# A change to a kernel

A Trainium2 kernel in raw Bass. Each change is traced through the code before it is run; then its result is given, and at the end why.

## The inputs

From the reference program:

~~~python
D_MODEL = 1024
BATCH = 1
SEQ = 256
DEPTH = 2
CHUNK = 64
Q_BLOCK = 128
N_MIXERS = 2
DIFF_HEADS = 8
DIFF_HEAD_DIM = D_MODEL // (2 * DIFF_HEADS)
SB_HEADS = 16
SB_HEAD_DIM = D_MODEL // SB_HEADS
N_GROUPS = 4
EXPERTS_PER_GROUP = 8
N_EXPERTS = N_GROUPS * EXPERTS_PER_GROUP
TOP_K = 2
EXPERT_HIDDEN = D_MODEL // 2
MOE_BLOCK = 128
RMS_EPS = 1e-6
SUBLN_EPS = 1e-5
CTX_LEN = 256
GRID_W = 64
F_GROUPS = 4
F_GROUP_DIM = D_MODEL // 16
F_WIDTH = F_GROUPS * F_GROUP_DIM
G_HEADS = 4
G_HEAD_DIM = D_MODEL // 16
G_WIDTH = G_HEADS * G_HEAD_DIM
CHUNK_2 = 128
A_HEADS = 8
A_NOPE = D_MODEL // 16
A_ROPE = D_MODEL // 32
A_V = D_MODEL // 16
A_QK = A_NOPE + A_ROPE
A_WIDTH = A_HEADS * A_V
Q_LORA = D_MODEL // 4
KV_LORA = D_MODEL // 8
MIX_WIDTH = F_WIDTH + G_WIDTH + A_WIDTH
IN_WIDTH = 2 * F_WIDTH + 3 * G_WIDTH + Q_LORA + KV_LORA + A_ROPE + A_WIDTH
ROPE_BASE = 10000.0
EPS = 1e-6
_drawn_inputs = setup_inputs
def setup_inputs(seed=0):
    out = dict(first_inputs(seed))
    for name, value in second_inputs(seed + 1).items():
        if name != "x":
            out[name + "_2"] = value
    return out
def setup_inputs(seed=0):
    import zlib
    import numpy as np
    out = dict(_drawn_inputs(seed))
    spreads = {}
    factors = {'norm1_g': 4.693,
     'norm2_g': 3.53,
     'diff_lambda_k1': 8.0,
     'diff_lambda_q2': 8.0,
     'diff_subln_g': 5.337,
     'router_group_b': 7.454,
     'router_expert_b': 5.4,
     'final_norm_g': 2.733,
     'ctx_2': 6.105,
     'b_mod_2': 6.091,
     'norm_g_2': 7.726,
     'g_ln_g_2': 8.0,
     'g_bs_2': 8.0,
     'q_a_g_2': 8.0,
     'w_uq_2': 2.834,
     'kv_a_g_2': 8.0,
     'q_norm_g_2': 8.0,
     'k_norm_g_2': 8.0}
    for name, (base, spread) in spreads.items():
        noise = np.random.default_rng([zlib.crc32(name.encode()), seed]).standard_normal(out[name].shape)
        drawn = base * np.exp(spread * noise) if base else spread * noise
        out[name] = __import__('jax').numpy.asarray(drawn.astype(out[name].dtype))
    for name, factor in factors.items():
        out[name] = (out[name] * factor).astype(out[name].dtype)
    return out
~~~

## The kernel

This version passes the check below. Parts that the changes do not touch are left out, as marked.

~~~python
from collections import namedtuple
from contextlib import ExitStack
import concourse.bass as bass
import numpy as np
from concourse import mybir
F32 = mybir.dt.float32
I32 = mybir.dt.int32
ALU = mybir.AluOpType
ACT = mybir.ActivationFunctionType
AX = mybir.AxisListType
P = 128
D = 1024
S = 256
TT = S // P
KT = D // P
HEADS_D = 8
HEADS_S = 16
HD = 64
NG, NE = 4, 8
NX = NG * NE
FH = 512
FK = FH // P
RING = 6
KEPT = 1
SLOT = KT * 512
NBIG = -1e30
A_HEADS, A_QK, A_NOPE, A_ROPE, A_V = 8, 96, 64, 32, 64
# ... lines 28 to 48 left out
CONST_COLS = (("ident", P), ("suffix", P), ("minus", P), ("ones", P), ("before", P), ("iota", P), ("iota_over", P), ("iota_end", SLOTS),
              ("dist0", P), ("dist1", S), ("strict", 3 * P), ("prio4", NG), ("prio8", NE), ("ebase", NX))
CONST_W = sum(w for _, w in CONST_COLS)
# ... lines 52 to 54 left out
def constants():
# ... lines 56 to 64 left out
    first = np.concatenate([np.asarray(parts[n], np.float32) for n, _ in CONST_COLS], 1)
# ... lines 66 to 80 left out
class Chain:
    def __init__(self, eng, sem):
        self.eng, self.sem, self.n = eng, sem, 0
    def __call__(self, ins):
        self.n += 1
        ins.then_inc(self.sem, 1)
        self.eng.wait_ge(self.sem, self.n)
def build(nc, a, out):
    ctx = ExitStack()
    sb = lambda name, shape, dt=F32: ctx.enter_context(nc.sbuf_tensor(name, shape, dt))
    sems = {}
    def sem(name):
        if name not in sems:
            sems[name] = ctx.enter_context(nc.semaphore(name))
        return sems[name]
    with ctx:
        program(nc, a, out, sb, sem, ctx)
def program(nc, a, out, sb, sem, ctx):
    ring = sb("ring", [P, RING, SLOT])
    cst = sb("cst", [P, CONST_W])
# ... lines 101 to 107 left out
    bank = [psum[:, i, :] for i in range(8)]
# ... lines 109 to 115 left out
    ident = C["ident"]
# ... lines 117 to 132 left out
    line = rows[:, 4, 512:1024]
# ... lines 134 to 150 left out
    def line_rows(k, n, c):
        return rows[32 * k + c:32 * (k + n - 1) + c + 1:32, 4, 512:1024]
    cond = small[:, 0:24].rearrange("p (c t) -> p c t", c=3)
# ... lines 154 to 157 left out
    col_set = [[small[:, at_ + 8 * k:at_ + 8 * k + 8] for k in range(3)] for at_ in (488, 368, 392, 416, 440, 464)]
# ... lines 159 to 161 left out
    hT = carve(KT, S)
# ... lines 163 to 175 left out
    lqk = carve(4, HD)
    o_sq = hf_[:, 4 * S:8 * S].rearrange("p (u e) -> p u e", u=8)
    sub_col = small[:, 96:97]
# ... lines 179 to 226 left out
    rt_free = y_turn_at + TT * D + S + cut.at
# ... lines 228 to 234 left out
    loads = ["diff_w_in"] * 6 + ["diff_w_out"] * 2, ["sb_w_in"] * 6 + ["sb_w_out"] * 2
    EARLY = (2, 1)
    Y0_AT = (4, 5, 6, 7, 8)
    L_BASE = [4, 12 + 3 * NX - EARLY[0]]
    M_BASE = [12, 20 + 3 * NX - EARLY[0]]
    def expert_item(l, e, j):
        return M_BASE[l] + 3 * e - min(e, EARLY[l]) + j + l * sum(at_ <= e for at_ in Y0_AT)
    def y0_item(k):
        return M_BASE[1] + 3 * Y0_AT[k] - EARLY[1] + k
    def early_down(l, e):
        if e:
# ... lines 246 to 252 stand in the diff
    SPLIT_AT = 7
    SPLIT = expert_item(1, SPLIT_AT, 0)
    def gu_bank(l, e):
        return bank[0 if l or e >= TAIL else e % 2]
    def down_bank(l, e):
        return 5 + (0 if l and e < TAIL else e % 2)
    def slot(n):
        return n % RING if n < SPLIT else (n - SPLIT) % (RING - KEPT)
    def turn_of(n):
        return sum(slot(m) == slot(n) for m in range(n))
    def loaded(eng, n):
        eng.wait_ge(sem(f"loaded{slot(n)}"), 16 * (turn_of(n) + (slot(n) >= 4)))
    def free(n):
# ... lines 266 to 273 stand in the diff
    TURN = ((4, 5, 6, 3), (4, 5, 6, 0))
    def pair_half(n0, t, half):
        lo, hi = sorted((slot(n0), slot(n0 + 1)))
        c = t * 512 + half * S
        return ring[:, lo:hi + 1:hi - lo, c:c + S]
    block = ctx.enter_context(nc.Block())
    SECTIONS = {"f": (0, 512), "gv": (512, 512), "gq": (1024, 512), "kv": (1536, 160), "a": (1696, 512)}
    ORDER = (("kv", "gq", "gv", "f", "a"), ("kv", "gq", "f", "gv", "a"), ("kv",), ("kv", "gq", "f", "gv", "a"))
    Y0_BANKS = (4, 7)
    class Cut2:
        def __init__(self, first, count):
            self.room, self.at = ring[:, first:first + count, :].rearrange("p r n -> p (r n)"), 0
# ... lines 286 to 330 left out
    space_y = Space(
        hT=turned_y.rearrange("p (t s) -> p t s", t=KT), q=rows[:, 0:2, :].rearrange("p a b -> p (a b)").rearrange("p (h s) -> p h s", h=A_HEADS),
# ... lines 333 to 338 left out
    space_x = Space(
        hT=h_x, q=q_x, cqT=cq_x, w_fm=w_fm, w_gs=w_gs, tok=[heads(scratch[:, 768 * k:768 * k + 768]) for k in range(2)], sqr=heads(scratch[:, 1536:2304]),
# ... lines 341 to 379 left out
    def bank_taken(eng, f):
        if f >= 2:
# ... lines 382 to 384 left out
            eng.wait_ge(sem(name), nth(name, p, n + 1))
# ... lines 386 to 395 left out
    def section(p, s_):
        w = SECTIONS[s_][1]
        at_ = WEIGHTS2.index((p, s_)) % 2 if p else slot(y0_item(ORDER[0].index(s_)))
# ... lines 399 to 421 left out
    def mix_weights(eng, p, name):
        eng.dma_start(space(p).w_fm, a["w_fmix_2"][p // 2].rearrange("(c p) n -> p c n", p=P)).then_inc(sem(name), 16)
        eng.dma_start(space(p).w_gs, a["g_ws_2"][p // 2].rearrange("h p q -> p h q")).then_inc(sem(name), 16)
    def small_weights(eng, l, name):
        put = lambda dst, src, s_: eng.dma_start(dst, src).then_inc(sem(s_), 16)
# ... lines 427 to 430 left out
        for t_, src in ((qa_g, "q_a_g_2"), (kva_g, "kv_a_g_2"), (qn_g, "q_norm_g_2"), (kn_g, "k_norm_g_2"),
                         (ln_g, "g_ln_g_2")):
            put(t_, a[src][l:l + 1, :].to_broadcast((P, a[src].shape[1])), name)
    def small_in(eng, p):
        eng.wait_ge(*((sem("small_in"), 192), (sem("small_x"), 32), (sem("pool_weights"), 128 + 160))[min(p, 2)])
# ... lines 436 to 438 left out
    def sp_second(sp):
        last = expert_item(1, NX - 1, 2)
        sp.wait_ge(free(last), turn_of(last) + 1)
        for r, (p, what) in enumerate(WEIGHTS2):
            if r >= 2:
                sp.wait_ge(*weights_used(r - 2))
            if isinstance(what, str):
                w, src = SECTIONS[what][1], w_in_part(p // 2, what)
            else:
                w, src = 512, a["w_out_2"][p // 2][:, what * 512:(what + 1) * 512].rearrange("(t p) n -> p t n", t=KT)
# ... lines 449 to 498 left out
    def gain2(dve, link, p):
        dve.wait_ge(sem("rows2_in"), 48 * (p + 1))
        if p % 2:
            gain, _, g_ = col_set[4 + p // 2]
# ... lines 503 to 520 left out
    def keep_warm(b, n):
        for _ in range(n):
            nc.tensor.matmul(bank[b][:, 0:S], ident, cst[:, 5 * P:7 * P], start=True, stop=True, skip_group_check=True)
    def turn_stream(pe, p, ts, banks, spare=0, idle=(0, 0)):
        for i in range(TT):
            keep_warm(spare, idle[i])
            pe.wait_ge(sem("h2"), nth("h2", p, i + 1))
            for t in ts:
                dst = bank[banks[(t - ts[0]) // 2]][:, (t % 2 * TT + i) * P:(t % 2 * TT + i + 1) * P]
                src = h2[p % 2][:, i, :]
# ... lines 531 to 533 left out
    def take_turned(act, copy, p, ts, banks):
        for t in ts[::2]:
            act.wait_ge(sem("h2T_mm"), nth("h2T_mm", p, t // 2 + 1))
            if p % 2:
                gain, shift, _ = col_set[4 + p // 2]
# ... lines 539 to 543 left out
    def fill_mm(mm, p, n, halves, b):
        s_, i = fills(p)[n]
# ... lines 546 to 557 left out
    def take_fill(act, link, copy, p, n, b):
        s_, i = fills(p)[n]
        act.wait_ge(sem("in_mm"), nth("in_mm", p, n + 1))
        c0, w = SECTIONS[s_]
        src = bank[b]
# ... lines 563 to 566 left out
        elif s_ in ("f", "gq"):
# ... lines 568 to 574 left out
        V = nc.vector
# ... lines 576 to 596 left out
    def c_norm(dve, link, p):
        V = nc.vector
# ... lines 599 to 601 left out
        part = rsc[:, 4 * s + (2 if p == 2 else 0):4 * s + 4]
# ... lines 603 to 616 left out
    def v_squares(dve, link, p):
        V = nc.vector
        g_, m_, r_ = v_views(p)
# ... lines 620 to 628 left out
    def v_root(act, p):
        part = lr[:, 8 * (p % 2):8 * (p % 2) + 8]
        act.wait_ge(sem("v_ss"), nth("v_ss", p, 1))
        nc.scalar.activation(part, part, ACT.Sqrt, scale=1.0 / HD, bias=small[:, 40:41]).then_inc(sem("v_rms"), 1)
    def v_norm(dve, link, p):
        V = nc.vector
        g_, _, r_ = v_views(p)
# ... lines 636 to 640 left out
    def act_steps(act, link, copy):
# ... lines 642 to 650 left out
        def take_unit(p, n):
            k, i = units(p)[n]
            t_ = space(p).tok[n % 2]
# ... lines 654 to 766 left out
    def dve_steps(dve, link):
        V = nc.vector
        def unit_squares(p, n):
            t_, sqr = space(p).tok[n % 2], space(p).sqr
# ... lines 771 to 774 left out
        def unit_norm(p, n):
            k, i = units(p)[n]
            t_ = space(p).tok[n % 2]
# ... lines 778 to 800 left out
        def spatial_gate(p):
            g_ = proj[p % 2]
            dve.wait_ge(sem("sg_mm"), nth("sg_mm", p, 1))
            for hd in range(4):
                u_ = g_[:, :, 512 + hd * HD:512 + (hd + 1) * HD]
                src = bank[space(p).sg][:, hd * P:(hd + 1) * P].rearrange("p (t e) -> p t e", t=TT)
# ... lines 807 to 845 left out
        V = nc.vector
# ... lines 847 to 912 left out
    def pe_steps(pe, mm):
        T = nc.tensor
# ... lines 915 to 1052 left out
    def pe_second(pe, mm):
        T = nc.tensor
        turn_c, unit_mm, unit_turn, front, attention = pe_steps(pe, mm)
        def in_half(p, n):
            f, first = n // 2, n % 2 == 0
# ... lines 1058 to 1063 left out
        def out_half(p, n):
            f, first = n // 2, n % 2 == 0
# ... lines 1066 to 1103 left out
        for n, js in enumerate(X1_IN):
# ... lines 1105 to 1115 left out
    def _(sp):
        def room(n):
            if n >= RING:
                sp.wait_ge(free(n), turn_of(n))
        def weight(l, n):
            room(L_BASE[l] + n)
            if l == 0 and n == 6:
                sp.wait_ge(sem("ada_used"), KT * 2 - 3)
            W = a[loads[l][n]][0]
            if n < 6:
# ... lines 1126 to 1141 stand in the diff
            sp.wait_ge(sem("ada_used"), KT * (LAST0, LAST1)[l])
            for e in range(EARLY[l]):
                w = a["expert_w_down"][l, e].rearrange("(t p) n -> p t n", p=P)
                if e:
                    sp.dma_start(work[:, 4096:6144].rearrange("p (t n) -> p t n", t=2), w[:, 0:2, :]).then_inc(sem("first_in1"), 16)
                    sp.dma_start(rows[:, 0:2, :], w[:, 2:4, :]).then_inc(sem("first_in1"), 16)
                else:
                    sp.dma_start(work[:, 2048 * l:2048 * l + 4096].rearrange("p (t n) -> p t n", t=FK), w).then_inc(sem("first_in0"), 16)
        def pieces(l, e, n0, pair):
            count, gate_at = (2, 6) if e < NX - 1 else (4, 2)
            for j in range(2):
                room(n0 + j)
            for q in range(count):
                for j, name in enumerate(pair):
                    w = a[name][l, e].rearrange("(p t) n -> p t n", p=P)
                    ts = slice(KT // count * q, KT // count * (q + 1))
                    done = sem(f"loaded{slot(n0 + j)}") if q == count - 1 else sem(f"first_in{gate_at + q}")
                    sp.dma_start(wslot(n0 + j, KT, 512)[:, ts, :], w[:, ts, :]).then_inc(done, 16)
            room(n0 + 2)
            w = a["expert_w_down"][l, e].rearrange("(t p) n -> p t n", p=P)
            for q in range(2):
                done = sem(f"loaded{slot(n0 + 2)}") if q else sem(f"first_in{(7, 5)[e - NX + 2]}")
                sp.dma_start(wdown(n0 + 2)[:, 2 * q:2 * q + 2, :], w[:, 2 * q:2 * q + 2, :]).then_inc(done, 16)
        def expert(l, e):
            if l and e in Y0_AT:
                k = Y0_AT.index(e)
                n, s_ = y0_item(k), ORDER[0][k]
                room(n)
                sp.dma_start(section(0, s_), w_in_part(0, s_)).then_inc(sem(f"loaded{slot(n)}"), 16)
# ... lines 1171 to 1175 left out
            for j, name in enumerate(pair):
                early(l, n0 + j)
                room(n0 + j)
                sp.dma_start(wslot(n0 + j, KT, 512), a[name][l, e].rearrange("(p t) n -> p t n", p=P)).then_inc(
                    sem(f"loaded{slot(n0 + j)}"), 16)
# ... lines 1181 to 1184 left out
            sp.dma_start(wdown(n0 + 2), a["expert_w_down"][l, e].rearrange("(t p) n -> p t n", p=P)).then_inc(
                sem(f"loaded{slot(n0 + 2)}"), 16)
        def overflow(l):
            last = expert_item(l, TAIL - 1, 2)
            for n in range(last - RING + l * KEPT + 1, last + 1):
                sp.wait_ge(free(n), turn_of(n) + 1)
            for e in range(NX):
                if e:
                    sp.wait_ge(sem(f"over_pe{l}"), 5 * NOVER * e)
                for n, name in enumerate(("expert_w_gate", "expert_w_up")):
                    sp.dma_start(wslot(n, KT, 512), a[name][l, e].rearrange("(p t) n -> p t n", p=P)).then_inc(sem(f"over_in{l}"), 16)
                sp.dma_start(wdown(2), a["expert_w_down"][l, e].rearrange("(t p) n -> p t n", p=P)).then_inc(sem(f"over_in{l}"), 16)
            sp.wait_ge(sem(f"over_pe{l}"), 5 * NOVER * NX)
        for l in range(2):
            for n in range(8):
                weight(l, n)
            if l == 0:
                sp.wait_ge(sem("ada_used"), KT * 3)
            for e in range(NX):
                if e == TAIL:
                    sp.wait_ge(sem("cnt"), EACH["cnt"] * l + 1)
# ... lines 1206 to 1211 left out
    def _(pool):
        def row_load(i, src, s_):
            pool.dma_start(rows[:, i, :], src).then_inc(sem(s_), 16)
        def ada_load(i):
# ... lines 1216 to 1218 left out
            for k, n, which, c in runs(g):
                src = a["ada_w"][which] if which < 2 else a["w_mod_2"][which - 2]
                pool.dma_start(ada_in[:, i % 3, 512 * k:512 * (k + n)],
                               src[:, c * 512:(c + n) * 512].rearrange("(p t) n -> p t n", t=KT)[:, t, :]).then_inc(sem(f"ada_in{i % 3}"), 16)
        def ada_bias(g):
            for c in conds_of(g):
                for k, n, which, c0 in runs(g):
                    src = a["ada_b"][which:which + 1] if which < 2 else a["b_mod_2"][which - 2:which - 1]
                    pool.dma_start(line_rows(k, n, c - conds_of(g)[0]),
                                   src[:, c0 * 512:(c0 + n) * 512].rearrange("a (k n) -> (a k) n", k=n)).then_inc(sem("ada_bias"), 16)
        def ada_store(g):
            pool.wait_ge(sem("ada_row"), g)
            for c in conds_of(g):
                for k, n, which, c0 in runs(g):
                    at_ = which * 6 * D if which < 2 else 12 * D + ((c - 1) * 2 + which - 2) * 3 * D
                    dst = modf[:, at_ + c0 * 512:at_ + (c0 + n) * 512].rearrange("o (k n) -> (o k) n", k=n)
                    pool.dma_start(dst, line_rows(k, n, c - conds_of(g)[0])).then_inc(sem("ada_out"), 16)
        def stored(g):
            pool.wait_ge(sem("ada_out"), line_count(g))
        def norm_load(n):
            l, half = n // 2, n % 2
            r = 6 * l + 3 * half
            pool.wait_ge(sem("h_done"), TT * n)
            for dst, src in zip(col_set[n], (mod[r + 1:r + 2, :], mod[r:r + 1, :], a["norm2_g" if half else "norm1_g"][l:l + 1, :])):
                pool.dma_start(dst, src.rearrange("a (p t) -> p (a t)", p=P)).then_inc(sem("norm_in"), 16)
        def gate2_load(l):
# ... lines 1245 to 1247 left out
            for k in range(2):
                pool.dma_start(gate2[k * SLOTS:(k + 1) * SLOTS, :], mod[r:r + 1, k * FH:(k + 1) * FH].to_broadcast(
                    (SLOTS, FH))).then_inc(sem("gate2_in"), 16)
        def router_load(l):
            pool.dma_start(r_w[:, :, 0:NG], a["router_group_w"][l].rearrange("(p t) n -> p t n", t=KT)).then_inc(sem("pool_weights"), 16)
            pool.dma_start(r_w[:, :, NG:], a["router_expert_w"][l].rearrange("(p t) n -> p t n", t=KT)).then_inc(sem("pool_weights"), 16)
            pool.dma_start(r_b[:, 0:NG], a["router_group_b"][l:l + 1, :].to_broadcast((P, NG))).then_inc(sem("pool_weights"), 16)
# ... lines 1255 to 1266 stand in the diff
                ada_load(i)
                g = i // 8
                if g > LAST0 * l and i % 8 == 2:
                    ada_store(g)
                if g > LAST0 * l and i % 8 == 4:
                    stored(g)
                    ada_bias(g + 1)
                    if g in (1, 5):
                        row_load(2, mod[6 * l + 2:6 * l + 3, :].to_broadcast((P, D)), "gate1_in")
                    if g in (2, 6):
                        norm_load(2 * l + 1)
# ... lines 1278 to 1283 stand in the diff
            if l == 0:
                ada_store(LAST0)
                stored(LAST0)
                norm_load(2)
                ada_bias(LAST0 + 1)
            else:
# ... lines 1290 to 1293 left out
                for n in range(SPLIT - RING, SPLIT):
                    if slot(n) >= RING - KEPT:
                        pool.wait_ge(free(n), turn_of(n) + 1)
# ... lines 1297 to 1303 left out
            if l:
                row_load(2, a["final_norm_g"].rearrange("(a n) -> a n", a=1).to_broadcast((P, D)), "norm_in")
# ... lines 1306 to 1339 left out
    def _(act):
        link = Chain(act, sem("act_step"))
        copy = lambda o_, i_: nc.scalar.activation(o_, i_, ACT.Copy)
        def square_norm(n):
            for t in range(TT):
                if n:
                    act.wait_ge(sem("x_done" if t else "x_half"), n)
                else:
                    act.wait_ge(sem("x_in"), 16)
                link(nc.scalar.activation(h[:, t, :], x[:, t, :], ACT.Square, accum_out=ss[:, t:t + 1]))
                act.wait_ge(sem("eps"), 1)
# ... lines 1351 to 1362 stand in the diff
            for t in range(TT):
                nc.scalar.activation(h[:, t, :].rearrange("p (k c) -> p k c", k=KT), x[:, t, :].rearrange("p (c k) -> p k c", k=KT),
                                     ACT.Copy, scale=rstd[:, t:t + 1]).then_inc(sem("h_done"), 1)
        def take_qkv(l):
            for i in range(12):
                act.wait_ge(sem("qkv_mm"), EACH["qkv_mm"] * l + i + 1)
                src = bank[i % 4][:]
                if i < 8:
                    dst = (qT, kT)[i // 4][:, 2 * (i % 4):2 * (i % 4) + 2, :]
                    ins = nc.scalar.activation(dst, src.rearrange("p (c s) -> p c s", c=2), ACT.Copy,
                                               scale=HD ** -0.5 if i < 4 else 1.0)
                else:
                    ins = copy(v[:, (i - 8) // 2, (i % 2) * 512:(i % 2 + 1) * 512], src)
# ... lines 1376 to 1397 left out
        def take_oT(l):
            for j in range(4):
                act.wait_ge(sem("oT_mm"), j + 1)
                nc.scalar.activation(oT[:, 2 * j:2 * j + 2, :], bank[j][:].rearrange("p (t s) -> p t s", t=2), ACT.Copy,
                                     scale=sub_col).then_inc(sem("oT"), 1)
        def take_gathered(l, c, b):
            act.wait_ge(sem("gat_mm"), EACH["gat_mm"] * l + c + 1)
            gain, shift, _ = col_set[2 * l + 1]
# ... lines 1406 to 1415 left out
        def overflow(l):
            o_pe, o_act_done = sem(f"over_pe{l}"), sem(f"over_act{l}")
            for step in range(NX * NOVER):
                act.wait_ge(o_pe, 5 * step + 1)
                copy(o_selT.rearrange("p t n -> p (t n)"), bank[2][:, 0:S]).then_inc(o_act_done, 1)
                gain, shift, _ = col_set[2 * l + 1]
# ... lines 1422 to 1429 left out
        def experts(l):
# ... lines 1431 to 1434 left out
            for e in range(NX):
# ... lines 1436 to 1447 left out
                if l and e in Y0_AT:
# ... lines 1449 to 1451 left out
                    act.sem_inc(free(y0_item(k)), 1)
# ... lines 1453 to 1457 left out
                act.sem_inc(free(n0), 1)
                act.sem_inc(free(n0 + 1), 1)
# ... lines 1460 to 1473 left out
        nc.scalar.activation(cond, cond, ACT.Silu).then_inc(sem("cond"), 1)
# ... lines 1475 to 1506 left out
    def _(dve):
        link = Chain(dve, sem("dve_step"))
        V = nc.vector
        def ada_take(g):
            dve.wait_ge(sem("ada_used"), KT * g)
            dve.wait_ge(sem("ada_bias"), line_count(g))
            V.tensor_tensor(line, bank[7], line, ALU.add).then_inc(sem("ada_row"), 1)
        def diag(n, t):
            dve.wait_ge(sem("rms"), TT * n + t + 1)
            link(V.reciprocal(rstd[:, t:t + 1], ss[:, t:t + 1]))
            V.tensor_scalar(h[:, t, :], x[:, t, :], rstd[:, t:t + 1], None, ALU.mult).then_inc(sem("h_done"), 1)
        def gain_cols(n):
            gain, _, g_ = col_set[n]
            dve.wait_ge(sem("norm_in"), 48 * n)
            link(V.scalar_tensor_tensor(gain, gain, 1.0, g_, ALU.add, ALU.mult))
        def ada_sum(g):
            for t in range(KT):
                i = KT * (g - 1) + t
                now, before = ada_in[:, i % 3, :], ada_in[:, (i - 1) % 3, :]
                dve.wait_ge(sem(f"ada_in{i % 3}"), in_count(i))
                if t:
                    dve.wait_ge(sem("ada_used"), i)
                    ins = V.scalar_tensor_tensor(now, now, cond[:, 0, t:t + 1], before, ALU.mult, ALU.add)
                else:
# ... lines 1531 to 1549 stand in the diff
            part = kT.rearrange("p a b -> p (a b)")[:, 0:KT * (NG + NX)].rearrange("p (t n) -> p t n", t=KT)
            gain_cols(2 * l + 1)
            dve.wait_ge(sem("pool_weights"), 64 * (l + 1))
            link(V.tensor_tensor(part, r_w, of_chunk(shift), ALU.mult))
            V.tensor_reduce(kT[:, 2, 0:NG + NX], part.rearrange("p t n -> p n t"), AX.X, ALU.add).then_inc(sem("r_bias"), 1)
            link(V.tensor_tensor(r_w, r_w, of_chunk(gain), ALU.mult))
            dve.wait_ge(sem("r_bias"), 2 * l + 2)
            link(V.tensor_tensor(r_b, r_b, bank[5][:, 0:NG + NX], ALU.add))
        def update_x(n, name, scr):
# ... lines 1559 to 1567 left out
            for j in range(4):
                dve.wait_ge(sem("hT_mm"), 4 * (n + 1) + j + 1)
# ... lines 1570 to 1572 left out
                V.tensor_copy(hT[:, 2 * j:2 * j + 2, :], bank[TURN[1][j]].rearrange("p (t s) -> p t s", t=2)).then_inc(
                    sem("hT_done"), 1)
# ... lines 1575 to 1660 left out
        def choose_tail(l, i):
# ... lines 1662 to 1667 left out
            V.tensor_tensor(w_, w_, share[:, :, e:e + 1].unsqueeze(3).to_broadcast((P, TT, 2, LIST)), ALU.mult).then_inc(
# ... lines 1669 to 1747 left out
        V.memset(bank[7], 0.0).then_inc(sem("line_zero"), 1)
        link(V.memset(small[:, 40:41], 1e-6))
        V.memset(small[:, 41:42], 1e-5).then_inc(sem("eps"), 1)
        dve.wait_ge(sem("cond"), 1)
        first_norm()
        for l in range(2):
# ... lines 1754 to 1756 left out
            if l == 0:
                dve.wait_ge(sem("lam_in"), 16 * 5)
                link(V.tensor_tensor(lqk[:, 0:4:2, :], lqk[:, 0:4:2, :], lqk[:, 1:4:2, :], ALU.mult))
                V.tensor_reduce(lvec[:, 0:2], lqk[:, 0:4:2, :], AX.X, ALU.add).then_inc(sem("lam_dot"), 1)
# ... lines 1761 to 1772 left out
                for j in range(4):
                    o4 = o.rearrange("p t (h e) -> p t h e", h=HEADS_D)[:, :, 2 * j:2 * j + 2, :]
                    r4 = small[:, 80:96].rearrange("p (t h) -> p t h", t=TT)[:, :, 2 * j:2 * j + 2]
                    V.tensor_tensor(o4, o4, r4.unsqueeze(3).to_broadcast((P, TT, 2, P)), ALU.mult).then_inc(sem("sub_done"), 1)
# ... lines 1777 to 1811 left out
    def _(pe):
        T = nc.tensor
        def mm(out_, lhsT, rhs, start, stop):
            return T.matmul(out_, lhsT, rhs, start=start, stop=stop, skip_group_check=True)
        def ada_item(i):
# ... lines 1817 to 1830 stand in the diff
            ins.then_inc(sem("ada_used"), 1)
        def transpose_h(n):
            for tile in range(TT):
                if tile and n:
                    keep_warm((1, 2, 1)[n - 1], (8, 2, 8)[n - 1])
                if n % 2:
                    pe.wait_ge(sem("x_done" if tile else "x_half"), n)
                else:
                    pe.wait_ge(sem("h_done"), TT * n + tile + 1)
                for t in range(KT):
                    dst = bank[TURN[n % 2][t // 2]][:, (t % 2 * TT + tile) * P:(t % 2 * TT + tile + 1) * P]
                    src = (x if n % 2 else h)[:, tile, :]
# ... lines 1843 to 1848 stand in the diff
                n = b + (i // 2 if i < 8 else 4 + i % 2)
                if i < 10:
                    loaded(pe, n)
# ... lines 1852 to 1864 stand in the diff
                        pe.sem_inc(sem("qkv_mm"), 1)
                    else:
                        ins.then_inc(sem("qkv_mm"), 1)
                else:
                    tile = (i - 8) // 2
                    for t in range(KT):
                        ins = mm(bank[i % 4][:], hT[:, t, tile * P:(tile + 1) * P], w[:, t, :], t == 0, t == KT - 1)
                    if tile:
                        ins.then_inc(free(n), 1)
                        pe.wait_ge(free(n), turn_of(n) + 1)
# ... lines 1875 to 1879 left out
        def projection(l):
            b = L_BASE[l]
            for hf in range(2):
                loaded(pe, b + 6 + hf)
            for i in range(4):
                tile, hf = i // 2, i % 2
                w = wslot(b + 6 + hf, KT, 512)
# ... lines 1887 to 1892 left out
            for hf in range(2):
                pe.wait_ge(sem("proj_mm"), EACH["proj_mm"] * l + 4)
                pe.sem_inc(free(b + 6 + hf), 1)
# ... lines 1896 to 1940 left out
        def stick_attention():
            pe.wait_ge(sem("qkv"), 24)
            for k in range(HEADS_S + 2):
                if k < HEADS_S:
# ... lines 1945 to 1949 left out
                    mm(b[:, S:384], kT[lo:lo + HD, c, P:S], qT[lo:lo + HD, c, P:S], False, True).then_inc(sem("s_z"), 1)
# ... lines 1951 to 1957 left out
                if k >= 2:
# ... lines 1959 to 1966 left out
                    mm(b[lo:lo + HD, P:S], v[:, 1, hd], sb_a[:, j % 2, S:384], False, True).then_inc(sem("s_pv"), 1)
# ... lines 1968 to 1972 left out
        def router(l):
            pe.wait_ge(sem("pool_weights"), 64 * (l + 1))
            for tile in range(TT):
                for t in range(KT):
                    if tile == 0 and t % 2 == 0:
                        pe.wait_ge(sem("hT_done"), HT_AT[2 * l + 1] + t // 2 + 1)
# ... lines 1979 to 1991 left out
            pe.wait_ge(sem("h_done"), TT * (2 * l + 2))
# ... lines 1993 to 2007 left out
            return ins
        def gate_piece(l, e, n0):
            count, at_ = (2, 6) if e < NX - 1 else (4, 2)
            def wait(t):
                if t == KT - KT // count:
# ... lines 2013 to 2024 stand in the diff
        def turn(src):
            for j in range(2):
                ins = T.transpose(bank[2][:, j * P:(j + 1) * P], src[:, j * P:(j + 1) * P], ident)
            return ins
        def down(n, src, b, early=None, piece=None):
            w = early or [wdown(n)[:, t, :] for t in range(FK)]
            for t in range(FK):
                if piece:
                    piece(t)
                for k in range(2):
                    ins = mm(bank[b][k * SLOTS:(k + 1) * SLOTS, :], src[:, t % 2, t // 2 * SLOTS:(t // 2 + 1) * SLOTS],
                             w[t][:, k * 512:(k + 1) * 512], t == 0, t == FK - 1)
            return ins
        def overflow(l):
            o_pe, o_act_done, o_dve = (sem(f"over_{n_}{l}") for n_ in ("pe", "act", "dve"))
            pe.wait_ge(sem("out_ev"), EACH["out_ev"] * l + TAIL)
            for step in range(NX * NOVER):
# ... lines 2042 to 2044 left out
                for tile in range(TT):
                    T.transpose(bank[2][:, tile * P:(tile + 1) * P], o_sel[:, tile].rearrange("p k n -> p (k n)"), ident)
# ... lines 2047 to 2081 left out
        def experts(l):
            front, attention = pe_steps(pe, mm)[3:]
            for e in range(NX):
# ... lines 2085 to 2128 left out
                elif e < NX - 2:
                    loaded(pe, n0 + 2)
                pe.wait_ge(sem("hidT"), EACH["hidT"] * l + e + 1)
                if l and 0 < e <= TAIL:
                    pe.wait_ge(sem("out_ev"), EACH["out_ev"] * l + e)
                elif e >= 2:
                    pe.wait_ge(sem("out_ev"), EACH["out_ev"] * l + e - 1)
                ins = down(n0 + 2, hidT, down_bank(l, e), early_down(l, e) if e < EARLY[l] else None,
# ... lines 2137 to 2160 stand in the diff
                transpose_h(2)
            qkv(l)
            (diff_attention, stick_attention)[l]()
            projection(l)
            for i in (28, 29, 30) if l == 0 else (62, 63):
                ada_item(i)
# ... lines 2167 to 2170 left out
NAMES = (
    "x", "c", "norm1_g", "norm2_g", "ada_w", "ada_b", "diff_w_in", "diff_w_out", "diff_lambda_q1", "diff_lambda_k1",
    "diff_lambda_q2", "diff_lambda_k2", "diff_subln_g", "sb_w_in", "sb_w_out", "router_group_w", "router_group_b",
# ... lines 2174 to 2188 left out
~~~

## The check

Each version is built for the chip and then run in the instruction-level simulator with its race detector on. The run must end, and the outputs must be finite and agree with the reference within bounds. A version can fail by a data race, a semaphore race, a deadlock, NaN or inf, wrong values, a read of memory that it has not written, or a refusal by the build. The simulator fills memory that was never written with NaN and refuses most reads of bytes that still belong to an earlier tile.

## Change 1, to the kernel above

~~~diff
--- before.py
+++ after.py
@@ -246,7 +246,7 @@
             return [work[:, 4096:5120], work[:, 5120:6144], rows[:, 0, :], rows[:, 1, :]]
         return [work[:, 2048 * l + 1024 * t:2048 * l + 1024 * (t + 1)] for t in range(FK)]
     def early_in(eng, l, e):
-        eng.wait_ge(*((sem("first_in1"), 48) if e else (sem("first_in0"), 16 * (l + 2))))
+        eng.wait_ge(*((sem("first_in1"), 64) if e else (sem("first_in0"), 16 * (l + 3))))
     def down_done(eng, l, e):
         down = expert_item(l, e, 2)
         eng.wait_ge(*((sem("early_used"), EARLY[0] * l + e + 1) if e < EARLY[l] else (free(down), turn_of(down) + 1)))
@@ -266,8 +266,9 @@
         return sem(f"used{slot(n)}")
     def wslot(n, rows_, cols):
         return ring[:, slot(n), :].rearrange("p (t n) -> p t n", t=rows_)[:, :, 0:cols] if cols else None
-    def first_in(t):
-        return ring[:, t // 2, t % 2 * 2048:(t % 2 + 1) * 2048]
+    def first_in(a_, q):
+        return ring[:, 2 * a_ + q // 2, q % 2 * 2048:(q % 2 + 1) * 2048]
+    FIRST_TURN = (4, 5, 6, 4)
     def wdown(n):
         return ring[:, slot(n), :].rearrange("p (t n) -> p t n", t=FK)
     OVER_BANKS = (1, 3, 4, 6)
@@ -1126,16 +1127,24 @@
                 src = W[:, n * 512:(n + 1) * 512].rearrange("(p t) n -> p t n" if l else "(t p) n -> p t n", t=KT)
             else:
                 src = W[:, (n - 6) * 512:(n - 5) * 512].rearrange("(t p) n -> p t n", t=KT)
-            sp.dma_start(wslot(L_BASE[l] + n, KT, 512), src).then_inc(sem(f"loaded{slot(L_BASE[l] + n)}"), 16)
+            rest = slice(4 if l == 0 and n < 2 else 0, KT)
+            sp.dma_start(wslot(L_BASE[l] + n, KT, 512)[:, rest, :], src[:, rest, :]).then_inc(sem(f"loaded{slot(L_BASE[l] + n)}"), 16)
         for k, name in enumerate(("c", "c_2", "c_ctx_2")):
             src = a[name] if len(a[name].shape) == 2 else a[name].rearrange("(a n) -> a n", a=1)
             sp.dma_start(cond[:, k, :], src.rearrange("a (p t) -> p (a t)", p=P)).then_inc(sem("cond_in"), 16)
-        first = a["ada_w"][0][:, 0:2048].rearrange("(p t) n -> p t n", t=KT)
-        for t in range(KT):
-            sp.dma_start(first_in(t), first[:, t, :]).then_inc(sem(f"first_in{t}"), 16)
-            if t == 2:
-                sp.dma_start(cst[:], a["consts"]).then_inc(sem("consts"), 16)
-                sp.dma_start(x[:], a["x"][0].rearrange("(t p) d -> p t d", p=P)).then_inc(sem("x_in"), 16)
+        first = a["ada_w"][0][:, 0:2048].rearrange("(p t) (s a n) -> p t s a n", t=KT, s=2, a=2)
+        sp.dma_start(x[:], a["x"][0].rearrange("(t p) d -> p t d", p=P)).then_inc(sem("x_in"), 16)
+        for a_ in range(2):
+            for q in range(4):
+                for t in range(2):
+                    sp.dma_start(first_in(a_, q)[:, t * 1024:(t + 1) * 1024].rearrange("p (s n) -> p s n", s=2),
+                                 first[:, 2 * q + t, :, a_, :]).then_inc(sem(f"first_in{4 * a_ + q}"), 16)
+                if a_ == 0 and q == 1:
+                    sp.dma_start(cst[:], a["consts"]).then_inc(sem("consts"), 16)
+            if a_ == 0:
+                for n in range(2):
+                    w = a["diff_w_in"][0][:, n * 512:(n + 1) * 512].rearrange("(t p) n -> p t n", t=KT)
+                    sp.dma_start(wslot(L_BASE[0] + n, KT, 512)[:, 0:4, :], w[:, 0:4, :]).then_inc(sem("w_first"), 16)
         def early(l, n):
             if n != M_BASE[l] + RING:
                 return
@@ -1255,12 +1264,12 @@
             pool.dma_start(r_b[:, NG:NG + NX], a["router_expert_b"][l:l + 1].rearrange("a g e -> a (g e)")
                            .to_broadcast((P, NX))).then_inc(sem("pool_weights"), 16)
         pool.wait_ge(sem("line_zero"), 1)
-        pool.dma_start(line_rows(0, 4, 0), a["ada_b"][0:1, 0:2048].rearrange("a (k n) -> (a k) n", k=4)).then_inc(sem("first_bias"), 16)
-        pool.dma_start(line_rows(0, 2, 1), a["norm1_g"][0:1, :].rearrange("a (k n) -> (a k) n", k=2)).then_inc(sem("first_bias"), 16)
-        for k, name in enumerate(("diff_lambda_q1", "diff_lambda_k1", "diff_lambda_q2", "diff_lambda_k2")):
-            pool.dma_start(lqk[:, k, :], a[name][0:1, :].to_broadcast((P, HD))).then_inc(sem("lam_in"), 16)
-        pool.dma_start(sub_col, a["diff_subln_g"][0:1, :].rearrange("a p -> p a")).then_inc(sem("lam_in"), 16)
-        pool.wait_ge(sem("first_mm"), 1)
+        for s_ in range(2):
+            pool.dma_start(line_rows(2 * s_, 2, 0).rearrange("k (a j) -> k a j", a=2),
+                           a["ada_b"][0:1, s_ * D:(s_ + 1) * D].rearrange("o (a k j) -> (o k) a j", a=2, k=2)).then_inc(sem("first_bias"), 16)
+        pool.dma_start(line_rows(0, 2, 1).rearrange("k (a j) -> k a j", a=2),
+                       a["norm1_g"][0:1, :].rearrange("o (a k j) -> (o k) a j", a=2, k=2)).then_inc(sem("first_bias"), 16)
+        pool.wait_ge(sem("first_mm"), 2)
         ada_bias(1)
         for l in range(2):
             for i in range(8 * LAST0) if l == 0 else range(8 * LAST0 + 3, 8 * LAST1):
@@ -1278,6 +1287,10 @@
                         gate2_load(l)
                 if i == 2:
                     router_load(0)
+                if i == 8:
+                    for k, name in enumerate(("diff_lambda_q1", "diff_lambda_k1", "diff_lambda_q2", "diff_lambda_k2")):
+                        pool.dma_start(lqk[:, k, :], a[name][0:1, :].to_broadcast((P, HD))).then_inc(sem("lam_in"), 16)
+                    pool.dma_start(sub_col, a["diff_subln_g"][0:1, :].rearrange("a p -> p a")).then_inc(sem("lam_in"), 16)
                 if i == 8 * LAST0 + 6:
                     pool.wait_ge(sem("logits"), 1)
                     router_load(1)
@@ -1351,12 +1364,12 @@
                 nc.scalar.activation(ss[:, t:t + 1], ss[:, t:t + 1], ACT.Sqrt, scale=1.0 / D, bias=small[:, 40:41]).then_inc(sem("rms"), 1)
         def take_hT(n):
             gain, shift, _ = col_set[n]
-            if n == 0:
-                act.wait_ge(sem("first_line"), 2)
             for t in range(KT):
+                if n == 0 and t % 4 == 0:
+                    act.wait_ge(sem("first_line"), 2 + t // 2)
                 if t % 2 == 0:
                     act.wait_ge(sem("hT_mm"), 4 * n + t // 2 + 1)
-                nc.scalar.activation(hT[:, t, :], bank[TURN[0][t // 2]][:, t % 2 * S:(t % 2 + 1) * S], ACT.Identity,
+                nc.scalar.activation(hT[:, t, :], bank[(TURN[0] if n else FIRST_TURN)[t // 2]][:, t % 2 * S:(t % 2 + 1) * S], ACT.Identity,
                                      scale=gain[:, t:t + 1], bias=shift[:, t:t + 1]).then_inc(sem("hT_done"), 1)
         def scale_rows(n):
             act.wait_ge(sem("hT_done"), HT_AT[n] + 4)
@@ -1531,19 +1544,21 @@
                     ins = V.tensor_scalar(now, now, cond[:, 0, t:t + 1], None, ALU.mult)
                 ins.then_inc(sem("ada_used" if t < KT - 1 else "ada_sum"), 1)
         def first_norm():
-            dve.wait_ge(sem("consts"), 16)
             for t in range(TT):
                 diag(0, t)
-            dve.wait_ge(free(3), 1)
-            dve.wait_ge(sem("first_bias"), 32)
-            V.tensor_tensor(line, bank[7], line, ALU.add).then_inc(sem("first_line"), 1)
-            dve.wait_ge(sem("first_mm"), 1)
-            turned = bank[2].rearrange("p (i k r) -> p i k r", i=4, k=4)
-            by_row = lambda t_: t_.rearrange("p (k i) -> p i k", k=2)
-            gain, shift, g_ = col_set[0]
-            link(V.tensor_copy(by_row(g_), turned[:, :, 0:2, 1]))
-            link(V.scalar_tensor_tensor(by_row(gain), turned[:, :, 2:4, 0], 1.0, by_row(g_), ALU.add, ALU.mult))
-            V.tensor_copy(by_row(shift), turned[:, :, 0:2, 0]).then_inc(sem("first_line"), 1)
+            dve.wait_ge(sem("consts"), 16)
+            dve.wait_ge(sem("first_bias"), 48)
+            for a_ in range(2):
+                part = slice(a_ * S, (a_ + 1) * S)
+                dve.wait_ge(free(2 * a_ + 1), 1)
+                V.tensor_tensor(line[:, part], bank[7][:, part], line[:, part], ALU.add).then_inc(sem("first_line"), 1)
+                dve.wait_ge(sem("first_mm"), a_ + 1)
+                turned = bank[(3, 5)[a_]][:, 0:S].rearrange("p (i k r) -> p i k r", i=2, k=4)
+                by_row = lambda t_: t_[:, 4 * a_:4 * a_ + 4].rearrange("p (k i) -> p i k", k=2)
+                gain, shift, g_ = (by_row(t_) for t_ in col_set[0])
+                link(V.tensor_copy(g_, turned[:, :, 0:2, 1]))
+                link(V.scalar_tensor_tensor(gain, turned[:, :, 2:4, 0], 1.0, g_, ALU.add, ALU.mult))
+                V.tensor_copy(shift, turned[:, :, 0:2, 0]).then_inc(sem("first_line"), 1)
         def router_prep(l):
             gain, shift, _ = col_set[2 * l + 1]
             of_chunk = lambda c_: c_.unsqueeze(2).to_broadcast((P, KT, NG + NX))
@@ -1817,14 +1832,14 @@
             g, t, cs = group_of(i), i % KT, conds_of(group_of(i))
             if g in SUMMED:
                 pe.wait_ge(sem("ada_sum"), SUMMED.index(g) + 1)
-                pe.wait_ge(*((sem("ada_row"), g - 1) if g > 1 else (sem("first_line"), 1)))
+                pe.wait_ge(*((sem("ada_row"), g - 1) if g > 1 else (sem("first_line"), 3)))
                 for k in range(4):
                     ins = mm(bank[7][32 * k:32 * k + 1, :], C["ones"][:, 0:1], ada_in[:, i % 3, 512 * k:512 * (k + 1)], True, True)
                 ins.then_inc(sem("ada_used"), 1)
                 return
             pe.wait_ge(sem(f"ada_in{i % 3}"), in_count(i))
             if t == 0:
-                pe.wait_ge(*((sem("ada_row"), g - 1) if g > 1 else (sem("first_line"), 1)))
+                pe.wait_ge(sem("ada_row"), g - 1)
             for k in range(4):
                 ins = mm(bank[7][32 * k:32 * k + len(cs), :], cond[:, cs[0]:cs[-1] + 1, t], ada_in[:, i % 3, 512 * k:512 * (k + 1)],
                          t == 0, t == KT - 1)
@@ -1843,6 +1858,58 @@
                     ins = T.transpose(dst, src[:, t:D:KT] if n else src[:, t * P:(t + 1) * P], ident)
                     if tile and t % 2:
                         ins.then_inc(sem("hT_mm"), 1)
+        def first_product(a_, ts):
+            for t in ts:
+                if t % 2 == 0:
+                    pe.wait_ge(sem(f"first_in{4 * a_ + t // 2}"), 32)
+                for k in range(4):
+                    ins = mm(bank[7][32 * k:32 * k + 1, a_ * S:(a_ + 1) * S], cond[:, 0, t:t + 1],
+                             first_in(a_, t // 2)[:, t % 2 * 1024 + k * S:t % 2 * 1024 + (k + 1) * S], t == 0, t == KT - 1)
+                if t % 4 == 3:
+                    ins.then_inc(free(2 * a_ + t // 4), 1)
+        def first_turn(ts):
+            for t in ts:
+                for tile in range(TT):
+                    ins = T.transpose(bank[FIRST_TURN[t // 2]][:, (t % 2 * TT + tile) * P:(t % 2 * TT + tile + 1) * P],
+                                      h[:, tile, t * P:(t + 1) * P], ident)
+                if t % 2:
+                    ins.then_inc(sem("hT_mm"), 1)
+        def first_cols(a_):
+            pe.wait_ge(sem("first_line"), 2 * a_ + 1)
+            for i in range(2):
+                ins = T.transpose(bank[(3, 5)[a_]][:, i * P:(i + 1) * P], line[:, a_ * S + i * P:a_ * S + (i + 1) * P], ident)
+            ins.then_inc(sem("first_mm"), 1)
+        def qkv_part(i, ts):
+            w = wslot(L_BASE[0] + i // 2, KT, 512)
+            for c in range(2):
+                for t in ts:
+                    if i == 0 and c == 0:
+                        pe.wait_ge(sem("hT_done"), t + 1)
+                    col = (i % 2) * 256 + c * P
+                    ins = mm(bank[i][:, c * S:(c + 1) * S], w[:, t, col:col + P], hT[:, t, :], t == 0 and c == 0, t == KT - 1)
+            return ins
+        def head():
+            pe.wait_ge(sem("cond"), 1)
+            pe.wait_ge(sem("line_zero"), 1)
+            first_product(0, range(0, 4))
+            pe.wait_ge(sem("consts"), 16)
+            pe.wait_ge(sem("h_done"), TT)
+            first_turn(range(0, 6))
+            first_product(0, range(4, 6))
+            keep_warm(0, 2)
+            first_product(0, range(6, KT))
+            first_cols(0)
+            keep_warm(0, 5)
+            for i in range(4):
+                if i == 0:
+                    pe.wait_ge(sem("w_first"), 32)
+                qkv_part(i, range(0, 4))
+                if i == 0:
+                    first_turn(range(6, KT))
+                elif i == 1:
+                    first_product(1, range(0, KT))
+                elif i == 2:
+                    first_cols(1)
         def qkv(l):
             b = L_BASE[l]
             for i in range(12):
@@ -1852,13 +1919,16 @@
                 if i >= 4:
                     pe.wait_ge(sem("qkv"), EACH["qkv"] * l + i - 3)
                 w = wslot(n, KT, 512)
-                if i < 8:
+                if i < 4 and l == 0:
+                    ins = qkv_part(i, range(4, KT))
+                elif i < 8:
                     for c in range(2):
                         for t in range(KT):
                             col = (i % 2) * 256 + c * P
                             if i == 0 and c == 0:
                                 pe.wait_ge(sem("hT_done"), HT_AT[2 * l] + t + 1)
                             ins = mm(bank[i % 4][:, c * S:(c + 1) * S], w[:, t, col:col + P], hT[:, t, :], t == 0, t == KT - 1)
+                if i < 8:
                     if i % 2:
                         ins.then_inc(free(n), 1)
                         pe.wait_ge(free(n), turn_of(n) + 1)
@@ -2013,12 +2083,12 @@
                     loaded(pe, n0)
                     loaded(pe, n0 + 1)
                 elif t % (KT // count) == 0:
-                    pe.wait_ge(sem(f"first_in{at_ + t * count // KT}"), 16 + 32 * (l + 1))
+                    pe.wait_ge(sem(f"first_in{at_ + t * count // KT}"), 32 * (l + 2))
             return wait
         def down_piece(l, e, n0):
             def wait(t):
                 if t == 0:
-                    pe.wait_ge(sem(f"first_in{(7, 5)[e - NX + 2]}"), 16 + 16 * (l + 1))
+                    pe.wait_ge(sem(f"first_in{(7, 5)[e - NX + 2]}"), 16 * (l + 3))
                 if t == 2:
                     loaded(pe, n0 + 2)
             return wait
@@ -2137,24 +2207,7 @@
                            down_piece(l, e, n0) if e >= NX - 2 else None)
                 ins.then_inc(sem("early_used") if e < EARLY[l] else free(n0 + 2), 1)
             scatter(l, NX - 1)
-        pe.wait_ge(sem("consts"), 16)
-        pe.wait_ge(sem("cond"), 1)
-        pe.wait_ge(sem("line_zero"), 1)
-        for t in range(KT):
-            pe.wait_ge(sem(f"first_in{t}"), 16)
-            for k in range(4):
-                ins = mm(bank[7][32 * k:32 * k + 1, :], cond[:, 0, t:t + 1], first_in(t)[:, 512 * k:512 * (k + 1)], t == 0, t == KT - 1)
-            if t % 2:
-                ins.then_inc(free(t // 2), 1)
-            if t == 5:
-                transpose_h(0)
-            elif 1 < t < KT - 1:
-                keep_warm(0, 2)
-        pe.wait_ge(sem("first_line"), 1)
-        for i in range(4):
-            ins = T.transpose(bank[2][:, i * P:(i + 1) * P], line[:, i * P:(i + 1) * P], ident)
-        ins.then_inc(sem("first_mm"), 1)
-        keep_warm(0, 5)
+        head()
         for l in range(2):
             if l:
                 keep_warm(2, 9)
~~~

### Trace

1. Hunks, in order.
 - `early_in`: thresholds on `first_in1` and `first_in0` rise by 16.
 - `first_in(a_, q)`: new map onto ring slots 0..3; `FIRST_TURN = (4, 5, 6, 4)` names PSUM banks.
 - SP: items 4 and 5 load only chunks 4..7 under `loaded`; chunks 0..3 go under new `w_first`; `x` is loaded before the first ada weights, which come as 16 DMAs in two halves.
 - Pool: the bias is permuted into `line` (`first_bias` 48), `first_mm` wait becomes 2, lambda loads move to `i == 8`.
 - ACT `take_hT(0)`: staged `first_line` waits, new banks.
 - DVE `first_norm`: two halves, banks 7, 3, 5.
 - PE: `ada_item` waits, new `head()` and its helpers, split qkv, `gate_piece` and `down_piece` thresholds.

2. Do the `first_in` counts agree? Each of the eight semaphores now takes two DMAs, 32, where it took 16. `early_in` for e=1: 32 plus two DMAs is 64. For e=0: 32+16 = 48 = 16*(0+3), then 64 for l=1. `gate_piece`: a gate and an up DMA per layer, so 32+32(l+1) = 32(l+2). `down_piece`: 32+16(l+1) = 16(l+3). Semaphore names do not overlap: gate 6 or 2,3,4; down 7 or 5. All agree.

3. Ring bytes. `first_in(a_, q)` is slot 2a+q//2, half q%2, 2048 wide, filled by t=0,1 at 1024 each. SLOT is 4096, so a=0 fills slots 0,1 and a=1 fills 2,3. PE waits 32 at each even t, covering both DMAs. `ins.then_inc(free(2 * a_ + t // 4), 1)` at t=3 and t=7 gives used0..used3 one each, after the last read of that slot. SP's `room(6)` on slot 0 needs used0 >= 1, which follows t=3 of half 0. Items 4 and 5 occupy slots 4,5, which have no earlier tenant, so the unguarded `w_first` DMAs meet nothing. Their bytes (chunks 0..3) are disjoint from the later `rest`. `loaded` for slot 4 turn 0 is 16*(0+1), one DMA. The weight slots hold.

4. Is every weight chunk awaited? `qkv_part(0, range(0,4))` follows `w_first` 32, both DMAs; items 4 and 5 are both covered for i=0..3. The second part runs in `qkv(0)` behind `loaded(pe, n)`. Source layout for l=0 is "(t p)" in both, so chunks match `hT`'s t*128+p channels.

5. Values of the first line. Column of the source is s*1024 + a*512 + n; row k takes k*256 of (s n), so s=k//2 and the offset is (k%2)*256. Bias: row 2s+k at a*256+j comes from s*D + a*512 + k*256 + j, the same. The gain rows 1 and 33 use the same split. After transposing 128 columns i of half a, row 32k of channel a*512+(k%2)*256+i*128+p lands in `turned[:, i, k, 0]`. `by_row` puts it at column 4a+2(k%2)+i, i.e. channel 128*(4a+2(k%2)+i)+p. Scale is rows k=2,3, shift rows 0,1, norm gain r=1. The permutation is consistent, and `first_bias` 48 is three DMAs.

6. Written-bits in bank 7. Half 0 uses columns 0:256, start at t=0 only, with no other start in bank 7 among its three calls. Half 1's start clears the whole bank on each quadrant, as the Trainium skill's PSUM page says, but not data. Does that clear hurt half 0? Half 0 was complete, and DVE read it before `first_line` 1, which `first_cols(0)` awaited before `first_product(1)` was issued. That also excludes a PE write against DVE's read in that bank.

7. Split qkv accumulation. `start` is t==0 and c==0; c=1 finds its bits clear and overwrites. Between the parts, bank 0 must see no start. After `qkv_part(0, ...)` come `first_turn(6..7)` in bank 4, part 1 in bank 1, `first_product(1)` in bank 7, part 2 in bank 2, `first_cols(1)` in bank 5, part 3 in bank 3. Every `keep_warm(0, ...)` in `head()` precedes part 0, and `keep_warm(2,9)` is under `if l`. Sums survive into `qkv_part(i, range(4, KT))`.

8. Reused banks.
 - Bank 4: t=6,7 overwrite t=0,1. Part 0 has waited `hT_done` 4, so ACT has read both.
 - Bank 5: `first_cols(1)` overwrites t=2 (t=3 shares the bank), covered by the same `hT_done` 4.
 - Bank 3: part 3 overwrites the half-0 columns. DVE reads them before its `first_line` 3, which `first_cols(1)` awaits, ahead of part 3.
 - DVE's read of bank 5 precedes `first_line` 4, hence ACT's t=4 and PE's wait for `hT_done` 5.

9. Hang check on the head. ACT t=0 needs `first_line` 2, from `first_mm` 1, from `first_cols(0)`, from `first_line` 1, from used1. Part 0 then proceeds with t=0..3. ACT t=4 needs `first_line` 2+2=4, from used3 and `first_mm` 2; PE reaches both without needing t>=4. `hT_mm` counts 1,2,3, then 4 at t=7, before ACT's t=6 wait of 4. No cycle.

10. Does ACT now write `hT` while `h` is still needed by t=6,7? The carving of `h` is left out. The retained `transpose_h(2)` already lets ACT write chunks after each `hT_mm` while later chunks of `h` are being turned, so those buffers must be separate. Gain and shift: DVE writes columns 4..7 while ACT reads 0..3, disjoint; `link` orders gain before the shift's increment.

11. `line` and Pool. Half 1's DVE write is columns 256:512, apart from the transposes of 0:256. `ada_bias(1)` overwrites only after `first_mm` 2, hence after both reads. `first_product` needs cond and `line_zero`, both waited; `consts` precedes the first use of `ident`. DVE's diag reads `x` through `rms`, behind ACT's `x_in`; it needs no constants.

12. `ada_item`: the non-summed branch loses `first_line`, but PE has already passed `first_line` 3 in `first_cols(1)`, after DVE's last bank 7 read. The summed branch's 3 is also right.

13. Lambda loads at `i == 8`. Could DVE's wait for `lam_in` 80 block Pool from reaching 8? `ada_load(8)` presumably waits on an earlier ada buffer. The lines placing `ada_sum` before that wait are left out. The count is still 5*16, and the window lies within the time those bytes were already reserved. The `g > 1 else first_line` guard kept only for `SUMMED` suggests that group 1 is summed by DVE, but the printed lines show no cycle. It stays a residual risk.

14. Weighing: counts, permutation, written-bits, bank reuse and waits all close. The riskiest new access is `first_cols(1)` and `first_turn(6..7)` overwriting banks 5 and 4, closed by `pe.wait_ge(sem("hT_done"), t + 1)` up to 4 inside part 0. The remaining doubt is the Pool order at `i == 8`. The forecast is that the version passes.

Verdict before the run: it passes the check (chance of passing: 83 in 100).

### Result

The version passed the check. It also gave the right result on a Trainium2 chip.

## Why change 1 passed

A near version failed with a semaphore race:

~~~text
SemaphoreRace: PE (I-11671) waits for semaphore $107 w_first >= 16, which can be met by SP (I-65) (incremented it to 16) and also by SP (I-66) (incremented it to 32): on hardware the wait may pass after either.
~~~

From that version to this one:

~~~diff
--- before.py
+++ after.py
@@ -1902,6 +1902,6 @@
             keep_warm(0, 5)
             for i in range(4):
-                if i % 2 == 0:
-                    pe.wait_ge(sem("w_first"), 16 * (i // 2 + 1))
+                if i == 0:
+                    pe.wait_ge(sem("w_first"), 32)
                 qkv_part(i, range(0, 4))
                 if i == 0:
~~~

It could most easily have broken at the two weight loads that share one semaphore. SP issues, for `n in range(2)`, two DMAs that each do `.then_inc(sem("w_first"), 16)`, with no wait between them, so both can be in flight on that semaphore.

The near version waited `16 * (i // 2 + 1)`: 16 before `qkv_part(0, ...)` and 32 before `qkv_part(2, ...)`. Its message names that first wait: PE (I-11671) at `w_first >= 16` can be met by SP (I-65) or SP (I-66). The total of 16 does not say that item 4's chunks 0..3 have landed.

The rule comes from the message. The Trainium skill's DMA page states the same hazard: with two DMAs in flight on one semaphore, the later one's engine completions can fill the earlier one's count, so only the full total proves landing.

Here `if i == 0: pe.wait_ge(sem("w_first"), 32)` waits for the whole total of both DMAs. Neither DMA alone reaches 32, and the later parts 1, 2 and 3 follow on PE behind it. The paired `first_in` loads keep the same rule: `first_product` waits 32 for two DMAs of 16, and `first_bias` waits 48 for three.

The trace in hindsight. Step 4 touched the deciding line, "`w_first` 32, both DMAs", but only as coverage: it did not say that a wait of 16 could be met by either DMA. Step 14 named banks 5 and 4 as the riskiest access instead. Recounted: `early_in` 64 and 48, the `first_in` thresholds 32(l+2) and 16(l+3), `first_line` 2 and 4, and `hT_mm` 4 all agree with the code.

Step 10 inferred separate `h` and `hT` buffers without the carving of `h`. Step 13 guessed at the Pool order and at the lambda bytes' reservation. The pass settles both doubts for this version: no hang at `i == 8` and no race on those bytes.

To carry over. When a change splits a load into several DMAs on one semaphore, check that each wait asks for the total of every increment that may be in flight by then, except one ordered after the increments the wait counts, since a partial total does not name which DMA landed.
